# A change to a kernel

A Trainium2 kernel in Tile for eight cores. Each change is traced through the code before it is run; then its result is given, and at the end why.

## The inputs

From the reference program:

~~~python
D_MODEL = 1024
BATCH = 1
SEQ = 512
DEPTH = 1
HEAD_DIM = 64
A_HEADS = 8
A_KV_HEADS = 2
B_HEADS = 8
B_KV_HEADS = 2
WINDOW = 128
BLOCK = 128
GRID_W = 64
ROPE_THETA = 10000.0
N_EXPERTS = 32
TOP_K = 4
D_FF = 1024
MOE_BLOCK = 128
SWIGLU_LIMIT = 7.0
SWIGLU_ALPHA = 1.702
LN_EPS = 1e-5
RMS_EPS = 1e-6
NEG_INF = -1e30
DN_ALPHA = (2.0 * DEPTH) ** 0.25
DN_BETA = (8.0 * DEPTH) ** -0.25
A_Q = A_HEADS * HEAD_DIM
A_KV = A_KV_HEADS * HEAD_DIM
B_Q = B_HEADS * HEAD_DIM
B_KV = B_KV_HEADS * HEAD_DIM
IN_SPLITS = (A_Q, A_KV, A_KV, B_Q, B_KV, B_KV, D_MODEL, D_MODEL)
IN_WIDTH = sum(IN_SPLITS)
IN_OFFSETS = tuple(int(o) for o in np.cumsum(IN_SPLITS)[:-1])
ALIBI_SLOPES = tuple(2.0 ** (-8.0 * (h + 1) / A_HEADS) for h in range(A_HEADS))
kernel_name = "hybrid_window_grid_attn_moe_deepnorm"
~~~

The reference program's inputs, by name, type and shape, before any split over the cores:

~~~text
x: bfloat16 [1, 512, 1024]
ln0_g: bfloat16 [1024]
ln0_b: bfloat16 [1024]
w_in: bfloat16 [1, 1024, 3584]
a_sink: bfloat16 [1, 8]
b_q_norm: bfloat16 [1, 64]
b_k_norm: bfloat16 [1, 64]
w_branch_a: bfloat16 [1, 512, 1024]
w_branch_b: bfloat16 [1, 512, 1024]
w_out: bfloat16 [1, 1024, 1024]
ln1_g: bfloat16 [1, 1024]
ln1_b: bfloat16 [1, 1024]
w_router: bfloat16 [1, 1024, 32]
b_router: bfloat16 [1, 32]
w_gate: bfloat16 [1, 32, 1024, 1024]
b_gate: bfloat16 [1, 32, 1024]
w_up: bfloat16 [1, 32, 1024, 1024]
b_up: bfloat16 [1, 32, 1024]
w_down: bfloat16 [1, 32, 1024, 1024]
b_down: bfloat16 [1, 32, 1024]
ln2_g: bfloat16 [1, 1024]
ln2_b: bfloat16 [1, 1024]
~~~

## The kernel

This version passes the check below. Parts that the changes do not touch are left out, as marked.

~~~python
import numpy as np
import concourse.bass as bass
from concourse import mybir
F32 = mybir.dt.float32
BF = mybir.dt.bfloat16
ALU = mybir.AluOpType
ACTF = mybir.ActivationFunctionType
AX = mybir.AxisListType
CORES = ("core_a", "core_b", "hbm")
GROUP = [list(range(8))]
ALPHA = 2.0 ** 0.25
NEG = -1e30
CAP = 128
def input_shard_spec():
    e = (None, CORES, None, None)
    b = (None, CORES, None)
    return {"w_gate": e, "w_up": e, "w_down": e, "b_gate": b, "b_up": b}
def _tables():
    tok = np.arange(512)
    row, col = tok // 64, tok % 64
    inv = 10000.0 ** (-np.arange(16, dtype=np.float64) * (2.0 / 32))
    ang_r = (row[:, None] * inv[None, :]).reshape(4, 128, 16).transpose(1, 0, 2).reshape(128, 64)
    ang_c = (col[:, None] * inv[None, :])[:128]
    ang = np.concatenate([ang_r, ang_c], 1)
    f32 = np.concatenate([np.cos(ang), np.sin(ang)], 1).astype(np.float32)
    return f32, (2.0 ** -(np.arange(8) + 1.0)).astype(np.float32).reshape(1, 8)
def build(tc, ins, outs):
# ... lines 28 to 37 left out
    cst = es.enter_context(tc.tile_pool(name="cst", bufs=1))
    wpool = es.enter_context(tc.tile_pool(name="wp", bufs=13))
    es_p = ExitStack()
    ps = [es_p.enter_context(tc.tile_pool(name="psA", bufs=1, space=bass.MemoryType.PSUM))]
    nbufs = {"bank": 5, "sm": 2, "o": 1}
    def bank(shape, dt=F32, name="bank", tag="bank"):
        return ps[0].tile(shape, dt, name=name, tag=tag, bufs=nbufs[tag])
    def small(shape, dt=F32, name="small"):
        return bank(shape, dt, name, "sm")
    def unit(name):
        return [wpool.tile([128, 4, 1024], BF, name=f"{name}{i}", tag="unit") for i in range(2)]
# ... lines 49 to 52 left out
    pa1 = es_1.enter_context(tc.tile_pool(name="pa1", bufs=1))
    pa = es_a.enter_context(tc.tile_pool(name="pa", bufs=1))
    xt = pa1.tile([128, 4, 1024], BF, name="xt")
    wi = pa1.tile([128, 8, 640], BF, name="wi")
    x_nat = x.rearrange("(t p) d -> p t d", p=128)
    def wslice(dst0, off, n):
        nc.sync.dma_start(out=wi[:, :, dst0:dst0 + n], in_=w_in[:, :, bass.ds(off, n)])
    tf = cst.tile([128, f32t.shape[1]], F32, name="tf")
    tb = cst.tile([128, 640], BF, name="tb")
    ident, selr, ones, tri, iota = [tb[:, i * 128:(i + 1) * 128] for i in range(5)]
    nc.gpsimd.memset(ones, 1.0)
    nc.gpsimd.affine_select(out=ident, in_=ones, pattern=[[1, 128]], base=0, channel_multiplier=-1, compare_op=ALU.is_equal, fill=0.0)
    gbr = pa1.tile([16, 128], BF, name="gbr")
    gbr1 = pa1.tile([16, 128], BF, name="gbr1")
    grow = pa1.tile([1, 192], BF, name="grow")
    as_row = lambda v: v.rearrange("(o d) -> o d", o=1)
    vecs = [as_row(ins["ln0_g"]), as_row(ins["ln0_b"]), ins["ln1_g"], ins["ln1_b"], ins["ln2_g"], ins["ln2_b"]]
    nc.gpsimd.dma_start(out=gbr[0:8, :], in_=ins["ln0_g"].rearrange("(k p) -> k p", p=128))
    nc.gpsimd.dma_start(out=gbr[8:16, :], in_=ins["ln0_b"].rearrange("(k p) -> k p", p=128))
    for t in range(4):
        (nc.sync if t % 2 else nc.scalar).dma_start(out=xt[:, t, :], in_=x_nat[:, t, :])
    nc.sync.dma_start(out=grow[:, 128:129], in_=ins["a_sink"][0:1, bass.ds(pid, 1)])
    nc.sync.dma_start(out=grow[:, 129:130], in_=slope_d[0:1, bass.ds(pid, 1)])
# ... lines 76 to 85 left out
    biasA = cst.tile([128, 384], BF, name="biasA")
    nc.gpsimd.iota(biasA[:], pattern=[[-1, 384]], base=128, channel_multiplier=1, allow_small_or_imprecise_dtypes=True)
    nc.gpsimd.affine_select(out=selr[0:6, :], in_=ones[0:6, :], pattern=[[0, 128]], base=-4, channel_multiplier=1, compare_op=ALU.is_ge, fill=0.0)
    xo = cst.tile([128, 512], BF, name="xo")
    wr = cst.tile([128, 8, 32], BF, name="wr")
    brow = cst.tile([1, 32], BF, name="brow")
    bdn = cst.tile([32, 1024], BF, name="bdn")
    bgr = cst.tile([64, 128], BF, name="bgr")
    brows = cst.tile([128, 1024], BF, name="brows")
    nc.gpsimd.memset(brows[:], 0.0)
    nc.gpsimd.memset(brows[32:33, :], 1.0)
    vrow = cst.tile([8, 512], BF, name="vrow")
    vb = [cst.tile([128, 512], BF, name=nm_) for nm_ in ("g0b", "b0b", "g1b", "b1b", "g2b", "b2b")]
    g0b, b0b, g1b, b1b, g2b, b2b = vb
    smalls = [(gbr1[0:8, :], ins["ln1_g"].rearrange("o (k p) -> (o k) p", p=128)),
              (gbr1[8:16, :], ins["ln1_b"].rearrange("o (k p) -> (o k) p", p=128)),
              (wr[:], ins["w_router"][0].rearrange("(k p) e -> p k e", p=128))]
    for h in range(2):
        smalls.append((xo[h * 64:(h + 1) * 64, :], x[bass.ds(pid * 64, 64), h * 512:(h + 1) * 512]))
    smalls.append((brow[:], ins["b_router"][:, :]))
    smalls.append((g0b[0:64, :], vecs[0][0:1, 0:512].broadcast_to([64, 512])))
    smalls.append((g0b[64:128, :], vecs[0][0:1, 512:1024].broadcast_to([64, 512])))
    smalls.append((b0b[0:64, :], vecs[1][0:1, 0:512].broadcast_to([64, 512])))
    smalls.append((b0b[64:128, :], vecs[1][0:1, 512:1024].broadcast_to([64, 512])))
    for n_ in range(2, 6):
        smalls.append((vrow[2 * n_ - 4:2 * n_ - 2, :], vecs[n_].rearrange("o (h f) -> (o h) f", h=2)))
    for i, nm in enumerate(("b_gate", "b_up")):
        smalls.append((bgr[i * 32:(i + 1) * 32, :], ins[nm][0].rearrange("e (f p) -> (e f) p", p=128)))
    smalls.append((brows[0:4, :], ins["b_up"][0]))
    smalls.append((bdn[:], ins["b_down"][0]))
    chain = []
    def stream(dst, src):
        d = nc.sync.dma_start(out=dst, in_=src)
        n_ = len(chain)
        depth = 8 if n_ < 18 else 4 if n_ < 76 else 6
        if len(chain) >= depth:
            tc.add_manual_dep(d.ins, chain[-depth].ins.name,
                              mybir.DependencyInfo(mybir.DependencyClass.Sync, mybir.DependencyReason.DATA),
                              reason="bounded backlog")
        chain.append(d)
        for _ in range(min(len(smalls), 1 if len(chain) % 5 else 2)):
            dst_, src_ = smalls.pop(0)
            nc.sync.dma_start(out=dst_, in_=src_)
    def stream_mat(dst, m):
        v = m.rearrange("(k p) n -> p k n", p=128)
        for k in range(8):
            stream(dst[k // 4][:, k % 4, :], v[:, k, :])
    wb = unit("wb")
    for h, nm in ((0, "w_branch_a"), (1, "w_branch_b")):
        v = ins[nm][0].rearrange("(s p) n -> p s n", p=64)
        for q in range(4):
            stream(wb[q // 2][h * 64:(h + 1) * 64, 2 * (q % 2):2 * (q % 2) + 2, :], v[:, 2 * q:2 * q + 2, :])
# ... lines 138 to 140 left out
    seltw = cst.tile([128, 256], BF, name="seltw")
    selt = seltw[:].rearrange("p (t m) -> p t m", t=4)
    hmf = cst.tile([128, 2, 64], F32, name="hmf")
    halfm = hmf[:].rearrange("p a b -> p (a b)")
    idf = cst.tile([128, 128], F32, name="idf")
    identf = idf[:]
    mhalf = cst.tile([128, 8], F32, name="mhalf")
    nc.vector.memset(mhalf[:], -0.5)
    def rsqrt(o, v, n):
        nc.gpsimd.tensor_tensor(out=o, in0=v, in1=mhalf[:, 0:n], op=ALU.pow)
    xT = pa.tile([128, 8, 512], BF, name="xT")
    st6 = pa1.tile([128, 4, 2, 6], F32, name="st6")
    mv = pa1.tile([128, 4, 2], F32, name="mv")
    gcf = cst.tile([128, 4, 8], F32, name="gcf")
    gb4 = cst.tile([128, 8, 4], BF, name="gb4")
    nat = pa.tile([128, 4, 6, 64], BF, name="nat")
    kA = pa.tile([128, 512], BF, name="kA")
    nc.gpsimd.memset(nat[:, :, 5, :], 0.0)
    nc.gpsimd.memset(kA[64:128, :], 0.0)
    warm = cst.tile([1, 8], F32, name="warm")
# ... lines 161 to 163 left out
    def warm_pe(n):
        for _ in range(n):
            tc.keep_in_program_order(nc.tensor.matmul(heat0[:], lhsT=ones, rhs=ones.unsqueeze(1).broadcast_to([128, 4, 128]), start=True, stop=True))
    warm_pe(7)
    for t in range(4):
        tp = bank([128, 8, 128], BF, name="tp")
        for k in range(8):
            tc.keep_in_program_order(nc.tensor.transpose(tp[:, k, :], xt[:, t, k * 128:(k + 1) * 128], ident))
        nc.scalar.copy(out=xT[:, :, t * 128:(t + 1) * 128], in_=tp[:])
        for h in range(2):
            nc.vector.bn_stats(out=st6[:, t, h, :], in_=xt[:, t, h * 512:(h + 1) * 512])
    gps = small([128, 4, 8], BF, name="gps")
    gpv = gps[:].rearrange("p a k -> p (a k)")
    nc.tensor.transpose(gpv[:, 0:16], gbr[:], ident[0:16, 0:16])
    nc.vector.tensor_copy(out=gcf[:, 0:2], in_=gps[:, 0:2])
    for a in range(2):
        nc.vector.tensor_copy(out=gb4[:, :, 2 * a:2 * a + 2], in_=gps[:, a, :].unsqueeze(2).broadcast_to([128, 8, 2]))
    nc.tensor.matmul(gqs[:], lhsT=ones[0:1, :], rhs=grow[:, 0:128], start=True, stop=True)
    warm_pe(6)
    gqk = pa1.tile([128, 2, 64], F32, name="gqk")
# ... lines 184 to 186 left out
    rstd = pa.tile([128, 4], F32, name="rstd")
    vep = pa1.tile([128, 4], F32, name="vep")
    sv = pa1.tile([128, 4, 3], F32, name="sv")
    nc.vector.tensor_scalar(out=vep[:], in0=mv[:, :, 1], scalar1=1e-5, scalar2=None, op0=ALU.add)
    nc.vector.tensor_scalar(out=sv[:, :, 0], in0=mv[:, :, 0], scalar1=-1.0, scalar2=None, op0=ALU.mult)
    wp_ = pa.tile([128, 8, 640], BF, name="wpr")
    wl = pa.tile([128, 8, 128], BF, name="wl")
# ... lines 194 to 198 left out
    st6r = pa1.tile([128, 4, 3, 2], BF, name="st6r")
# ... lines 200 to 203 left out
    shi = pa.tile([4, 640], BF, name="shi")
    slo = pa.tile([4, 640], BF, name="slo")
    def fold_act(c0, c1):
        for k in range(8):
            nc.scalar.activation(wp_[:, k, c0:c1], wi[:, k, c0:c1], ACTF.Copy, scale=gcf[:, 0, k:k + 1])
    def colsum(c0, c1):
        sA = small([4, 512], name="sA")
        n = c1 - c0
        for k in range(8):
            nc.tensor.matmul(sA[:, 0:n], lhsT=gb4[:, k, :], rhs=wi[:, k, c0:c1], start=(k == 0), stop=(k == 7))
        nc.scalar.copy(out=shi[:, c0:c1], in_=sA[:, 0:n])
        nc.vector.tensor_sub(out=slo[:, c0:c1], in0=sA[:, 0:n], in1=shi[:, c0:c1])
# ... lines 216 to 218 left out
    for k in range(8):
        for t in range(4):
            nc.tensor.matmul(pns[t // 2][:, t % 2, :], lhsT=xT[:, k, t * 128:(t + 1) * 128], rhs=wp_[:, k, 0:256], start=(k == 0 and t % 2 == 0), stop=False)
    skp = small([128, 2], name="skp")
    nc.tensor.matmul(skp[:], lhsT=ones[0:1, :], rhs=grow[:, 128:130], start=True, stop=True)
    skc = cst.tile([128, 2], F32, name="skc")
    nc.vector.tensor_copy(out=skc[:], in_=skp[:])
    nsk = cst.tile([128, 2], F32, name="nsk")
# ... lines 227 to 231 left out
    for t in range(4):
        tc.keep_in_program_order(nc.tensor.transpose(rp[:, t * 128:(t + 1) * 128], st6r[:, t].rearrange("p a b -> p (a b)"), ident))
    rows = pa.tile([6, 512], BF, name="rows")
    nc.scalar.copy(out=rows[:], in_=rp[:])
    for k in range(8):
        for t in range(4):
            nc.tensor.matmul(pns[t // 2][:, t % 2, 0:128], lhsT=xT[:, k, t * 128:(t + 1) * 128], rhs=wl[:, k, :], start=False, stop=False)
    for t in range(4):
        for sx in (shi, slo):
            nc.tensor.matmul(pns[t // 2][:, t % 2, :], lhsT=rows[0:4, t * 128:(t + 1) * 128], rhs=sx[:, 0:256], start=False, stop=(sx is slo and t % 2 == 1))
    cosG = pa.tile([128, 4, 2, 64], F32, name="cosG")
    sinG = pa.tile([128, 4, 2, 64], F32, name="sinG")
    gsw = pa1.tile([128, 2, 64], F32, name="gsw")
    gv = gqk[:].rearrange("p q (b s j) -> p (q b) s j", s=2, j=16)
    gw = gsw[:].rearrange("p q (b s j) -> p (q b) s j", s=2, j=16)
    nc.gpsimd.tensor_scalar(out=gw[:, :, 0, :], in0=gv[:, :, 1, :], scalar1=-1.0, scalar2=None, op0=ALU.mult)
    nc.gpsimd.tensor_copy(out=gw[:, :, 1, :], in_=gv[:, :, 0, :])
    for i in range(2):
        for tg, gsrc, dst in ((trig[0], gqk, cosG), (trig[1], gsw, sinG)):
            for b in range(2):
                if b == 0:
                    tv = tg[:, 0:64].rearrange("p (t j) -> p t j", t=4).unsqueeze(2).broadcast_to([128, 4, 2, 16])
                else:
                    tv = tg[:, 64:80].unsqueeze(1).unsqueeze(1).broadcast_to([128, 4, 2, 16])
                gb_ = gsrc[:, i, b * 32:(b + 1) * 32].rearrange("p (s j) -> p s j", s=2).unsqueeze(1).broadcast_to([128, 4, 2, 16])
                nc.gpsimd.tensor_mul(out=dst[:, :, i, b * 32:(b + 1) * 32].rearrange("p t (s j) -> p t s j", s=2), in0=tv, in1=gb_)
    nc.gpsimd.affine_select(out=biasA[:], in_=biasA[:], pattern=[[1, 384]], base=0, channel_multiplier=-1, compare_op=ALU.is_ge, fill=NEG)
    nc.gpsimd.affine_select(out=biasA[:], in_=biasA[:], pattern=[[-1, 384]], base=256, channel_multiplier=1, compare_op=ALU.is_ge, fill=NEG)
    nc.gpsimd.tensor_tensor(out=hmf[:, 0], in0=ident[:, 0:64], in1=ident[:, 64:128], op=ALU.add)
    nc.gpsimd.tensor_scalar(out=hmf[:, 0], in0=hmf[:, 0], scalar1=1.0 / 1024, scalar2=None, op0=ALU.mult)
    nc.gpsimd.tensor_copy(out=hmf[:, 1], in_=hmf[:, 0])
    nc.gpsimd.tensor_copy(out=identf, in_=ident)
    def spread(i, dst):
        bp = bank([128, 512], name="bp")
        for h in range(2):
            nc.tensor.matmul(bp[h * 64:(h + 1) * 64, :], lhsT=ident[0:8, 2 * i - 4 + h:2 * i - 3 + h].broadcast_to([8, 64]), rhs=vrow[:], start=True, stop=True)
        nc.scalar.copy(out=dst[:], in_=bp[:])
    gps1 = small([128, 2, 8], BF, name="gps1")
    nc.tensor.transpose(gps1[:].rearrange("p a k -> p (a k)"), gbr1[:], ident[0:16, 0:16])
    nc.vector.tensor_copy(out=gcf[:, 2:4], in_=gps1[:])
    wrf = cst.tile([128, 8, 2, 32], F32, name="wrf")
    onesf = cst.tile([128, 128], F32, name="onesf")
    nc.gpsimd.memset(onesf[:], 1.0)
    epsr = cst.tile([1, 2, 2], F32, name="epsr")
    nc.gpsimd.memset(epsr[:], 0.0)
    nc.gpsimd.memset(epsr[:, 0, 1:2], 1e-5)
    nc.gpsimd.memset(epsr[:, 1, 1:2], 4e-5)
    for i in range(2):
        nc.gpsimd.tensor_mul(out=wrf[:, :, i, :], in0=wr[:], in1=gcf[:, 2 + i, :].unsqueeze(2).broadcast_to([128, 8, 32]))
    pa2 = es_a.enter_context(tc.tile_pool(name="pa2", bufs=1, reuse_waits="tile"))
    R = pa.tile([128, 512], F32, name="R")
    Rp = small([128, 512], name="Rp")
    nc.tensor.matmul(Rp[:], lhsT=selr[0:6, :], rhs=rows[:], start=True, stop=True)
    colsum(256, 384)
    vt = pa.tile([128, 4, 128], BF, name="vt")
    sq = pa.tile([128, 4, 2, 64], F32, name="sq")
    ms = pa.tile([128, 4, 2], F32, name="ms")
    fs = pa.tile([128, 4, 2], F32, name="fs")
    t1 = pa.tile([128, 4, 128], F32, name="t1")
    t2 = pa.tile([128, 4, 128], F32, name="t2")
    qk = pa.tile([128, 4, 2, 64], F32, name="qk", tag="sq")
    for hh in range(2):
        hs = slice(hh * 2, hh * 2 + 2)
# ... lines 295 to 299 left out
        t2v = t2[:, hs].rearrange("p t (b s j) -> p t b s j", s=2, j=16)
        for s in range(2):
            nc.vector.tensor_mul(out=t2v[:, :, :, s, :], in0=pqv[:, :, :, 1 - s, :], in1=sg[:, :, :, s, :])
        if hh == 0:
            nc.scalar.copy(out=R[:], in_=Rp[:])
    rsb = rstd[:].unsqueeze(2).broadcast_to([128, 4, 2])
    nc.vector.reduce_sum(out=ms[:], in_=sq[:], axis=AX.X)
    nc.vector.tensor_mul(out=ms[:], in0=ms[:], in1=rsb)
    nc.vector.tensor_mul(out=ms[:], in0=ms[:], in1=rsb)
    nc.vector.tensor_scalar(out=ms[:], in0=ms[:], scalar1=1.0 / 64, scalar2=1e-6, op0=ALU.mult, op1=ALU.add)
    rsqrt(fs[:].rearrange("p a b -> p (a b)"), ms[:].rearrange("p a b -> p (a b)"), 8)
    nc.vector.tensor_add(out=t1[:], in0=t1[:], in1=t2[:])
    for t in range(4):
        nc.scalar.activation(vt[:, t, :], pns[t // 2][:, t % 2, 128:256], ACTF.Identity, scale=rstd[:, t:t + 1])
    qkA = pa.tile([128, 512], BF, name="qkA")
    def colproj(c0):
        pt = bank([128, 512], name="pt")
        for k in range(8):
            nc.tensor.matmul(pt[:], lhsT=wp_[:, k, c0:c0 + 128], rhs=xT[:, k, :], start=(k == 0), stop=False)
        for sx in (shi, slo):
            nc.tensor.matmul(pt[:], lhsT=sx[:, c0:c0 + 128], rhs=rows[0:4, :], start=False, stop=(sx is slo))
        return pt
    pA = colproj(256)
    nc.vector.scalar_tensor_tensor(out=qkA[:], in0=pA[:], scalar=0.125, in1=R[:], op0=ALU.mult, op1=ALU.mult)
    nc.vector.tensor_mul(out=kA[0:64, :], in0=pA[64:128, :], in1=R[64:128, :])
    def stats(nm, me, nq, ei):
        pm = bank([128, 2], name="pm")
        nc.tensor.matmul(pm[:], lhsT=onesf[0:1, :], rhs=epsr[:, ei, :], start=True, stop=False)
        for q in range(nq):
            nc.tensor.matmul(pm[:], lhsT=halfm, rhs=me[:, q, :], start=False, stop=(q == nq - 1))
        nmu = cst.tile([128, 1], F32, name=nm + "nmu")
        var = cst.tile([128, 1], F32, name=nm + "var")
        rr = cst.tile([128, 1], F32, name=nm + "rr")
        nc.vector.tensor_scalar(out=nmu[:], in0=pm[:, 0:1], scalar1=-1.0, scalar2=None, op0=ALU.mult)
        nc.vector.scalar_tensor_tensor(out=var[:], in0=nmu[:], scalar=pm[:, 0:1], in1=pm[:, 1:2], op0=ALU.mult, op1=ALU.add)
        rsqrt(rr[:], var[:], 1)
        return nmu, rr
    me0 = cst.tile([128, 1, 2], F32, name="me0")
    xoj = cst.tile([128, 512], BF, name="xoj", tag="sqj2")
    xoq = cst.tile([128, 512], BF, name="xoq", tag="sqj")
    tc.keep_in_program_order(nc.scalar.activation(xoj[:], xo[:], ACTF.Identity, accum_out=me0[:, 0, 0:1]))
    tc.keep_in_program_order(nc.scalar.activation(xoq[:], xo[:], ACTF.Square, accum_out=me0[:, 0, 1:2]))
    nmu0, rr0 = stats("l0", me0, 1, 0)
    h0a = cst.tile([128, 512], F32, name="h0a", tag="ha")
    nc.gpsimd.tensor_scalar(out=h0a[:], in0=xo[:], scalar1=nmu0[:, 0:1], scalar2=rr0[:, 0:1], op0=ALU.add, op1=ALU.mult)
    nc.gpsimd.affine_select(out=tri, in_=ones, pattern=[[1, 128]], base=0, channel_multiplier=-1, compare_op=ALU.is_gt, fill=0.0)
    nc.gpsimd.iota(iota, pattern=[[1, 128]], base=0, channel_multiplier=0, allow_small_or_imprecise_dtypes=True)
    nc.gpsimd.memset(seltw[:], 0.0)
    o_ps = bank([128, 512], name="o_ps", tag="o")
    order = [("A", 0), ("A", 1), ("A", 2), ("A", 3), ("B", 0), ("B", 1), ("B", 2), ("B", 3)]
    sc_of = {}
    wsc = []
    def span(kind, t):
        if kind == "B":
            return 0, 4
        return max(t - 1, 0), min(t + 2, 4)
    def scores(i):
# ... lines 357 to 359 left out
        if kind == "B":
            nc.tensor.matmul(sc[:], lhsT=qT[:, t * 128:(t + 1) * 128], rhs=kT[:], start=True, stop=False)
            nc.tensor.matmul(sc[:], lhsT=qlT[:, t * 128:(t + 1) * 128], rhs=kT[:], start=False, stop=True)
        else:
            n = (k1 - k0) * 128
            off = (k0 - (t - 1)) * 128
            nc.tensor.matmul(sc[:, 0:n], lhsT=qkA[:, t * 128:(t + 1) * 128], rhs=kA[:, k0 * 128:k1 * 128], start=True, stop=False)
            nc.tensor.matmul(sc[:, 0:n], lhsT=ident, rhs=biasA[:, off:off + n], start=False, stop=True)
        sc_of[i] = sc
    soft = {}
    def attend1(i):
# ... lines 371 to 373 left out
        nm = pa2.tile([128, 1], F32, name="nm", bufs=4)
        mx = pa2.tile([128, 1], F32, name="mx", bufs=4)
        nc.vector.reduce_max(out=mx[:], in_=sc[:, 0:n], axis=AX.X)
        if kind == "A":
            nc.vector.tensor_scalar(out=nm[:], in0=mx[:], scalar1=-1.0, scalar2=nsink, op0=ALU.mult, op1=ALU.min)
        else:
            nc.vector.tensor_scalar(out=nm[:], in0=mx[:], scalar1=-1.0, scalar2=None, op0=ALU.mult)
        pr = wsc[0][:, b3, :]
        sm = pa2.tile([128, 1], F32, name="sm", bufs=4)
        nc.scalar.activation(pr[:, 0:n], sc[:, 0:n], ACTF.Exp, bias=nm[:, 0:1], accum_out=sm[:, 0:1])
        if kind == "A":
            es_ = pa2.tile([128, 1], F32, name="es_", bufs=2)
            nc.scalar.activation(es_[:], sink, ACTF.Exp, bias=nm[:, 0:1])
        soft[i] = (pr, sm, es_ if kind == "A" else None)
    def attend2(i):
        kind, t = order[i]
# ... lines 390 to 396 left out
        ri = pa2.tile([128, 1], F32, name="ri", bufs=4)
# ... lines 398 to 400 left out
        for j in range(nk):
            nc.tensor.transpose(pT[:, j, :], pn_[:, j * 128:(j + 1) * 128], ident)
        nc.scalar.copy(out=pS[:, 0:nk, :], in_=pT[:, 0:nk, :])
        c0 = 0 if kind == "A" else 64
        for j in range(nk):
            nc.tensor.matmul(o_ps[c0:c0 + 64, t * 128:(t + 1) * 128], lhsT=vt[:, k0 + j, c0:c0 + 64], rhs=pS[:, j, :], start=(j == 0), stop=(j == nk - 1))
    scx = pa1.tile([128, 4, 1024], BF, name="scx", tag="xt")
    gat = scx[:, 0, :].rearrange("p (i f) -> p i f", i=2)
    grecv = scx[:, 1, :].rearrange("p (r i f) -> p r i f", r=8, i=2)
    def gate(i):
        pg = colproj(384 + 128 * i)
        gt = pa2.tile([128, 512], F32, name="gt", tag="gt", bufs=2)
        nc.vector.tensor_mul(out=gt[:], in0=pg[:], in1=R[:])
        return gt
# ... lines 415 to 418 left out
    wsc.append(pa1.tile([128, 10, 512], BF, name="wsc", tag="wi"))
    nc.vector.tensor_mul(out=fs[:], in0=fs[:], in1=rsb)
    nc.vector.tensor_scalar(out=fs[:, :, 0], in0=fs[:, :, 0], scalar1=0.125, scalar2=None, op0=ALU.mult)
    nc.vector.tensor_mul(out=qk[:].rearrange("p t q d -> p (t q) d"), in0=t1[:].rearrange("p t (q d) -> p (t q) d", q=2),
                         in1=fs[:].rearrange("p t q -> p (t q)").unsqueeze(2).broadcast_to([128, 8, 64]))
    nc.scalar.copy(out=nat[:, :, 0:2, :], in_=qk[:, :, 0, :].unsqueeze(2).broadcast_to([128, 4, 2, 64]))
    nc.scalar.copy(out=nat[:, :, 2, :], in_=qk[:, :, 1, :])
    nc.vector.tensor_sub(out=nat[:, :, 4, :], in0=qk[:, :, 0, :], in1=nat[:, :, 0, :])
# ... lines 427 to 435 left out
    for i, (c, nm_) in enumerate(((0, "qT"), (2, "kT"), (4, "qlT"))):
        tq = tqA[:, i, :] if i < 2 else tqB[:]
        for t in range(4):
            nc.tensor.transpose(tq[:, t * 128:(t + 1) * 128], nat[:, t, c:c + 2, :].rearrange("p c d -> p (c d)"), ident)
        tl = pa.tile([128, 512], BF, name=nm_)
        (nc.scalar.copy if i != 1 else nc.vector.tensor_copy)(out=tl[:], in_=tq)
        qkT.append(tl)
    qT, kT, qlT = qkT
    gts.append(gate(1))
    attend1(2)
    attend2(1)
# ... lines 447 to 462 left out
    oT = scx[:, 2, 0:512]
    nc.vector.tensor_copy(out=oT[:, 0:384], in_=o_ps[:, 0:384])
    with tc.collective(replica_groups=GROUP, shared_outs=[grecv], sems=1, stream="g") as cc:
        inc = 0
        for i in range(2):
            inc += cc.remote_dma_broadcast_einops(grecv[:, :, i, :], gat[:, i, :], remote_sem=cc.sems[0], rearrange="R p (S f) -> S p R f")
        cc.wait_inc(cc.sems[0], inc, acquire=[grecv])
    attend2(7)
    orecv = scx[:, 2, 512:1024].rearrange("p (r f) -> p r f", r=8)
    nc.vector.tensor_copy(out=oT[:, 384:512], in_=o_ps[:, 384:512])
    with tc.collective(replica_groups=GROUP, shared_outs=[orecv], sems=1, stream="o") as cc:
        inc = cc.remote_dma_broadcast_einops(orecv, oT, remote_sem=cc.sems[0], rearrange="R p (S f) -> S p R f")
        cc.wait_inc(cc.sems[0], inc, acquire=[orecv])
    qs = [slice(q * 256, q * 256 + 256) for q in range(2)]
    def add_stats(nm, dst, ops, ei):
        me = cst.tile([128, 2, 2], F32, name=nm + "me")
        sqj = cst.tile([128, 512], BF, name=nm + "sq", tag="sqj")
        for q in range(2):
            in0, sc_, in1 = ops(qs[q])
            nc.vector.scalar_tensor_tensor(out=dst[:, qs[q]], in0=in0, scalar=sc_, in1=in1, op0=ALU.mult, op1=ALU.add, accum_out=me[:, q, 0:1])
            nc.scalar.activation(sqj[:, qs[q]], dst[:, qs[q]], ACTF.Square, accum_out=me[:, q, 1:2])
        return me
    nc.gpsimd.tensor_mul(out=h0a[:], in0=h0a[:], in1=g0b[:])
    nc.gpsimd.tensor_add(out=h0a[:], in0=h0a[:], in1=b0b[:])
    heat0 = bank([128, 512], name="heat0")
    for i in range(6):
        tc.keep_in_program_order(nc.tensor.matmul(heat0[:], lhsT=ident, rhs=wb[0][:, 0, 0:512], start=True, stop=True))
    gvs = grecv.rearrange("p r i f -> p (r i) f")
    mer = scx[:, 3, 0:512].rearrange("p (n f) -> p n f", n=8)
    for a_, w_ in ((0, 4), (4, 2), (6, 2)):
        brA = bank([128, w_, 64], name="brA")
        brB = bank([128, w_, 64], name="brB")
        for n in range(w_):
            ncol = slice((a_ + n) * 128, (a_ + n + 1) * 128)
            for s in range(8):
                tc.keep_in_program_order(nc.tensor.matmul(brA[:, n, :], lhsT=wb[s // 4][0:64, s % 4, ncol], rhs=orecv[0:64, s, :], start=(s == 0), stop=(s == 7)))
                tc.keep_in_program_order(nc.tensor.matmul(brB[:, n, :], lhsT=wb[s // 4][64:128, s % 4, ncol], rhs=orecv[64:128, s, :], start=(s == 0), stop=(s == 7)))
        m1 = pa2.tile([128, w_, 64], F32, name="m1", tag="m1", bufs=2)
        m2_ = pa2.tile([128, w_, 64], F32, name="m2_", tag="m2", bufs=2)
        nc.vector.scalar_tensor_tensor(out=m1[:], in0=gvs[:, a_:a_ + w_, :], scalar=1.0, in1=brA[:], op0=ALU.add, op1=ALU.mult)
        nc.vector.scalar_tensor_tensor(out=m2_[:], in0=gvs[:, 8 + a_:8 + a_ + w_, :], scalar=1.0, in1=brB[:], op0=ALU.add, op1=ALU.mult)
        nc.vector.tensor_add(out=mer[:, a_:a_ + w_, :], in0=m1[:], in1=m2_[:])
    mix = bank([128, 512], name="mix")
    for k in range(8):
        for h in range(2):
            tc.keep_in_program_order(nc.tensor.matmul(mix[h * 64:(h + 1) * 64, :], lhsT=mer[:, k, :], rhs=wo[k // 4][:, k % 4, h * 512:(h + 1) * 512], start=(k == 0), stop=(k == 7)))
    scp = bank([64, 2, 32], name="scp")
    for k in range(8):
        tc.keep_in_program_order(nc.tensor.matmul(scp[:].rearrange("p i e -> p (i e)"), lhsT=onesf[:, 0:64], rhs=wrf[:, k].rearrange("p i e -> p (i e)"), start=(k == 0), stop=False))
    tc.keep_in_program_order(nc.tensor.matmul(scp[:, 1, :], lhsT=ones[0:1, 0:64], rhs=brow[:], start=False, stop=True))
    rsc = cst.tile([64, 2, 32], F32, name="rsc")
    pre = pa2.tile([128, 512], F32, name="pre")
    me1 = add_stats("l1", pre, lambda c: (h0a[:, c], 2.0 * ALPHA, mix[:, c]), 1)
    ht = [bank([128, 2, 128], name=f"ht{i}") for i in range(2)]
    for j in range(4):
        tc.keep_in_program_order(nc.tensor.transpose(ht[j // 2][:, j % 2, :], pre[:, j * 128:(j + 1) * 128], identf))
    nmu1, rr1 = stats("l1", me1, 2, 1)
    hT = pa2.tile([128, 4, 128], F32, name="hT", tag="gt", bufs=2)
    nc.vector.tensor_copy(out=hT[:, 0:2], in_=ht[0][:])
    nc.scalar.copy(out=hT[:, 2:4], in_=ht[1][:])
    nc.scalar.copy(out=rsc[:], in_=scp[:])
    spread(2, g1b)
    spread(3, b1b)
    h1 = cst.tile([128, 512], F32, name="h1")
    h1b = cst.tile([128, 512], BF, name="h1b")
    nc.vector.scalar_tensor_tensor(out=h1[:], in0=pre[:], scalar=nmu1[:, 0:1], in1=g1b[:], op0=ALU.add, op1=ALU.mult)
    lg = bank([64, 32], name="lg")
    for h in range(2):
        for j in range(4):
            nc.tensor.matmul(lg[:], lhsT=hT[:, j, h * 64:(h + 1) * 64], rhs=wrf[:, h * 4 + j, 0, :], start=(h == 0 and j == 0), stop=(h == 1 and j == 3))
    lgs = cst.tile([64, 32], F32, name="lgs")
    tc.keep_in_program_order(nc.vector.scalar_tensor_tensor(out=lgs[:], in0=rsc[:, 0, :], scalar=nmu1[0:64, 0:1], in1=lg[:], op0=ALU.mult, op1=ALU.add))
    tc.keep_in_program_order(nc.vector.scalar_tensor_tensor(out=lgs[:], in0=lgs[:], scalar=rr1[0:64, 0:1], in1=rsc[:, 1, :], op0=ALU.mult, op1=ALU.add))
    es_p.close()
    ps[0] = es.enter_context(tc.tile_pool(name="psB", bufs=1, space=bass.MemoryType.PSUM))
    nbufs["bank"] = 8
    es_a.close()
    es_1.close()
    pb = es.enter_context(tc.tile_pool(name="pb", bufs=1, reuse_waits="tile"))
    xs = pb.tile([128, 4, 8, 128], BF, name="xs")
    h1all = pb.tile([128, 4, 1024], BF, name="h1all")
    cx = pb.tile([128, 4, 4], F32, name="cx")
    rsr = [pb.tile([128, 4, 512], BF, name=f"rsr{h}") for h in range(2)]
    top = cst.tile([64, 8], F32, name="top")
    tc.keep_in_program_order(nc.vector.max(out=top[:], in_=lgs[:]))
    ntop = cst.tile([64, 1], F32, name="ntop")
    tc.keep_in_program_order(nc.vector.tensor_scalar(out=ntop[:], in0=top[:, 0:1], scalar1=-1.0, scalar2=None, op0=ALU.mult))
    ex = cst.tile([64, 32], F32, name="ex")
    nc.scalar.activation(ex[:], lgs[:], ACTF.Exp, bias=ntop[:, 0:1])
    tc.keep_in_program_order(nc.vector.scalar_tensor_tensor(out=h1b[:], in0=h1[:], scalar=rr1[:, 0:1], in1=b1b[:], op0=ALU.mult, op1=ALU.add))
    exm = cst.tile([64, 32], F32, name="exm")
    esum = cst.tile([64, 1], F32, name="esum")
    nc.vector.scalar_tensor_tensor(out=exm[:], in0=lgs[:], scalar=top[:, 3:4], in1=ex[:], op0=ALU.is_ge, op1=ALU.mult, accum_out=esum[:, 0:1])
    nc.vector.reciprocal(out=esum[:], in_=esum[:])
    comb = cst.tile([64, 32], F32, name="comb")
    nc.vector.tensor_scalar(out=comb[:], in0=exm[:], scalar1=esum[:, 0:1], scalar2=None, op0=ALU.mult)
    with tc.collective(replica_groups=GROUP, shared_outs=[cx[:]], sems=1, stream="c") as cc:
# ... lines 560 to 569 left out
    ctb = cst.tile([32, 64], BF, name="ctb")
    nc.scalar.copy(out=ctb[:], in_=ctp[:])
    h1a = cst.tile([128, 512], F32, name="h1a", tag="ha")
    tc.keep_in_program_order(nc.vector.scalar_tensor_tensor(out=h1[:], in0=h1[:], scalar=rr1[:, 0:1], in1=b1b[:], op0=ALU.mult, op1=ALU.add))
    nc.scalar.mul(h1a[:], h1[:], ALPHA)
    gu = [[pb.tile([128, 8, 128], BF, name=f"gu{i}{b}") for b in range(2)] for i in range(2)]
    sgs = [pb.tile([128, 8, 128], BF, name=f"sg{b}") for b in range(2)]
    tc.keep_in_program_order(nc.scalar.activation(warm[:], mhalf[0:1, :], ACTF.Sigmoid))
    yTs = [pb.tile([128, 4, 128], BF, name=f"yT{h}") for h in range(2)]
    for h in range(2):
        tc.keep_in_program_order(nc.gpsimd.memset(yTs[h][:], 0.0))
    for b in range(2):
        tc.keep_in_program_order(nc.gpsimd.memset(sgs[b][:], 0.0))
        for i in range(2):
            tc.keep_in_program_order(nc.vector.memset(gu[i][b][:], 0.0))
    s16 = pb.tile([128, 16], F32, name="s16")
    tc.keep_in_program_order(nc.vector.reduce_sum(out=s16[:], in_=ident.rearrange("p (b j) -> p j b", j=16), axis=AX.X))
    tc.keep_in_program_order(nc.vector.tensor_copy(out=seltw[:, 0:240].rearrange("p (t m) -> p t m", t=3)[:, :, 0:16], in_=s16[:].unsqueeze(1).broadcast_to([128, 3, 16])))
    tc.keep_in_program_order(nc.vector.tensor_copy(out=seltw[:, 240:256], in_=s16[:]))
    onehot = pb.tile([128, 4, 128], BF, name="onehot")
    tc.keep_in_program_order(nc.gpsimd.tensor_copy(out=onehot[:], in_=ident[:, 0:4].unsqueeze(2).broadcast_to([128, 4, 128])))
    tc.keep_in_program_order(nc.gpsimd.memset(onehot[32:33, :, :], 1.0))
    heat = bank([128, 512], name="heat")
    spread(4, g2b)
    spread(5, b2b)
    for i in range(4):
        nc.tensor.matmul(heat[:], lhsT=ident, rhs=g1b[:], start=True, stop=True)
    msk = pb.tile([128, 4, 4], BF, name="msk")
    nc.vector.tensor_scalar(out=msk[:], in0=cx[:], scalar1=0.0, scalar2=None, op0=ALU.is_gt)
    rk = bank([128, 20], name="rk")
    fl = lambda a: a.rearrange("p t e -> p (t e)")
    nc.tensor.matmul(rk[:, 0:16], lhsT=tri, rhs=fl(msk[:]), start=True, stop=False)
    for t in range(3):
        nc.tensor.matmul(rk[:, 4 * t + 4:16].rearrange("p (t e) -> p t e", e=4), lhsT=ones, rhs=msk[:, t, :].unsqueeze(1).broadcast_to([128, 3 - t, 4]), start=False, stop=(t == 2))
    for t in range(4):
        nc.tensor.matmul(rk[:, 16:20], lhsT=ones, rhs=msk[:, t, :], start=(t == 0), stop=(t == 3))
    for i in range(2):
        tc.keep_in_program_order(nc.tensor.matmul(heat[:], lhsT=tri, rhs=g1b[:], start=True, stop=True))
    cnt = pb.tile([1, 5], mybir.dt.int32, name="cnt")
    nc.vector.tensor_scalar(out=cnt[:, 0:4], in0=rk[0:1, 16:20], scalar1=1.0, scalar2=float(CAP), op0=ALU.max, op1=ALU.min)
    nc.vector.reduce_max(out=cnt[:, 4:5], in_=rk[0:1, 16:20], axis=AX.X)
    rnk = pb.tile([128, 4, 4], F32, name="rnk")
    bigm = pb.tile([128, 4, 4], F32, name="bigm")
# ... lines 613 to 615 left out
    sel = [pb.tile([128, 4, 128], BF, name=f"sel{t}") for t in range(4)]
# ... lines 617 to 622 left out
    for eng in engs:
        for e in range(4):
            shp[eng, e] = eng.shape_register(e)
        pat = [[(1, ns[e])] if eng is nc.tensor else [(1, ns[e]), (128, 4)] for e in range(4)]
        eng.move_shape([shp[eng, e] for e in range(4)], pat)
    shp1 = [nc.vector.shape_register(4 + e) for e in range(4)]
    nc.vector.move_shape(shp1, [[(1, ns[e])] for e in range(4)])
    top_cnt = nc.values_load(cnt[0:1, 4:5], min_val=0, max_val=512)
    dyn = lambda eng, e, ap: ap.shape_from_register(shp[eng, e])
    cxh = pb.tile([128, 2, 4, 4], BF, name="cxh")
    cxb, cxl = cxh[:, 0], cxh[:, 1]
    nc.vector.tensor_copy(out=cxb, in_=cx[:])
    nc.vector.tensor_sub(out=cxl, in0=cx[:], in1=cxb)
    def gather(es_):
        for k4, e in [(a, b) for a in range(2) for b in es_]:
            px = bank([128, 4, 128], name="px")
            for k in range(4):
                kk = k4 * 4 + k
                for t in range(4):
                    nc.tensor.matmul(dyn(nc.tensor, e, px[:, k, :]), lhsT=h1all[:, t, kk * 128:(kk + 1) * 128], rhs=dyn(nc.tensor, e, sel[t][:, e, :]), start=(t == 0), stop=(t == 3))
            o_ = xs[:, e, k4 * 4:k4 * 4 + 4, :]
            if k4:
                nc.scalar.activation(dyn(nc.scalar, e, o_), dyn(nc.scalar, e, px[:]), ACTF.Copy)
            else:
                nc.vector.tensor_copy(out=dyn(nc.vector, e, o_), in_=dyn(nc.vector, e, px[:]))
    wsl = pb.tile([128, 4], F32, name="wsl")
    def slot_weights():
        wps = bank([128, 4, 2], name="wps")
        for e in range(4):
            for t in range(4):
                nc.tensor.matmul(wps[:, e, :], lhsT=sel[t][:, e, :], rhs=cxh[:, :, t, e], start=(t == 0), stop=(t == 3))
        nc.vector.reduce_sum(out=wsl[:], in_=wps[:], axis=AX.X)
    selT = pb.tile([128, 4, 4, 128], BF, name="selT")
    bgf = cst.tile([128, 2, 4, 8], F32, name="bgf")
    bgp = bank([128, 64], BF, name="bgp")
    nc.tensor.transpose(bgp[:], bgr[:], ident[0:64, 0:64])
    nc.vector.tensor_copy(out=bgf[:].rearrange("p i e f -> p (i e f)"), in_=bgp[:])
    ys = pb.tile([128, 4, 1024], BF, name="ys")
    part = pb.tile([128, 4, 1024], BF, name="part", tag="xs")
    pacc = pb.tile([128, 4, 1024], BF, name="pacc")
    acts, downs = {}, {}
    def load_gu(e):
        wg, wu = unit(f"wg{e}"), unit(f"wu{e}")
        stream_mat(wg, ins["w_gate"][0, e])
        stream_mat(wu, ins["w_up"][0, e])
        return wg, wu
    def load_d(e):
        wd = unit(f"wd{e}")
        v = ins["w_down"][0, e].rearrange("(k p) n -> p k n", p=128)
        if e < 3:
            stream_mat(wd, ins["w_down"][0, e])
            downs[e] = lambda f, h: wd[f // 4][:, f % 4, h * 512:(h + 1) * 512]
        else:
            hv = [w_[:].rearrange("p k n -> p (k n)").rearrange("p (f n) -> p f n", f=8) for w_ in wd]
            for h in range(2):
                for q in range(4):
                    stream(hv[h][:, 2 * q:2 * q + 2, :], v[:, 2 * q:2 * q + 2, h * 512:(h + 1) * 512])
            downs[e] = lambda f, h: hv[h][:, f, :]
    dv1 = lambda e, ap: ap.shape_from_register(shp1[e])
    def proj(e, i, w_, f4):
        pg = bank([128, 4, 128], name="pg")
        for f in range(4):
            ff = f4 * 4 + f
            fs_ = slice(ff * 128, (ff + 1) * 128)
            if i:
                nc.tensor.matmul(dyn(nc.tensor, e, pg[:, f, :]), lhsT=brows[:, fs_], rhs=dyn(nc.tensor, e, onehot[:, e, :]), start=True, stop=False)
            for k in range(8):
                nc.tensor.matmul(dyn(nc.tensor, e, pg[:, f, :]), lhsT=w_[k // 4][:, k % 4, fs_],
                                 rhs=dyn(nc.tensor, e, xs[:, e, k, :]), start=(i == 0 and k == 0), stop=(k == 7))
        return pg
    def gate(e, wg):
# ... lines 694 to 705 left out
    def up(e, wu):
        uc, sg = gu[1][e % 2], acts[e]
        at = pb.tile([128, 8, 128], BF, name="at", bufs=2)
        for f4 in range(2):
            fs_ = slice(f4 * 4, f4 * 4 + 4)
            pg = proj(e, 1, wu, f4)
            nc.vector.tensor_scalar(out=dyn(nc.vector, e, uc[:, fs_]), in0=dyn(nc.vector, e, pg[:]), scalar1=8.0, scalar2=-6.0, op0=ALU.min, op1=ALU.max)
            nc.vector.tensor_mul(out=at[:, fs_], in0=uc[:, fs_], in1=sg[:, fs_])
        acts[e] = at
    def gate_up(e):
        wg, wu = load_gu(e)
        gate(e, wg)
        up(e, wu)
    def down(e, h, py, fs_):
        for f in fs_:
            tc.keep_in_program_order(nc.tensor.matmul(py[:], lhsT=acts[e][:, f, :], rhs=downs[e](f, h), start=(f == 0), stop=(f == 7)))
        if 7 in fs_:
            nc.scalar.activation(ys[:, e, h * 512:(h + 1) * 512], py[:], ACTF.Identity, scale=wsl[:, e:e + 1])
    def down_t(e, h):
        pyT = bank([128, 4, 128], name="pyT")
        for nb in range(4):
            for f in range(8):
                nc.tensor.matmul(dyn(nc.tensor, e, pyT[:, nb, :]), lhsT=downs[e](f, h)[:, nb * 128:(nb + 1) * 128],
                                 rhs=dyn(nc.tensor, e, acts[e][:, f, :]), start=(f == 0), stop=(f == 7))
        if h:
            nc.scalar.activation(dyn(nc.scalar, e, yTs[h][:]), dyn(nc.scalar, e, pyT[:]), ACTF.Copy)
        else:
            nc.vector.tensor_copy(out=dyn(nc.vector, e, yTs[h][:]), in_=dyn(nc.vector, e, pyT[:]))
    def turn(e, h):
        py = bank([128, 4, 128], BF, name="py")
        for nb in range(4):
            nc.tensor.transpose(py[:, nb, :], yTs[h][:, nb, :], ident)
        nc.scalar.activation(ys[:, e, h * 512:(h + 1) * 512], py[:].rearrange("p a b -> p (a b)"), ACTF.Identity, scale=wsl[:, e:e + 1])
    def transp(e):
        pt_ = bank([128, 4, 128], BF, name="pt_")
        for t in range(4):
            nc.tensor.transpose(pt_[:, t, :], sel[t][:, e, :], ident)
        nc.scalar.copy(out=selT[:, e], in_=pt_[:])
    def combine(es_, h, dst, prev):
        hs = slice(h * 512, (h + 1) * 512)
        pos = [bank([128, 512], name=f"po{t}") for t in range(4)]
        for e in es_:
            for t in range(4):
                first = e == es_[0]
                if prev is not None and t % 2:
                    nc.tensor.matmul(pos[t][:], lhsT=ident, rhs=prev[:, t, hs], start=True, stop=False)
                    first = False
                mm = nc.tensor.matmul(pos[t][:], lhsT=selT[:, e, t, :], rhs=ys[:, e, hs], start=first, stop=(e == es_[-1]))
                if prev is not None:
                    tc.keep_in_program_order(mm)
        for t in range(4):
            po = pos[t]
            if t % 2:
                nc.scalar.copy(out=dst[:, t, hs], in_=po[:])
            elif prev is None:
                nc.vector.tensor_copy(out=dst[:, t, hs], in_=po[:])
            else:
                nc.vector.tensor_add(out=dst[:, t, hs], in0=po[:], in1=prev[:, t, hs])
    gather((0, 1))
# ... lines 765 to 801 left out
    tmp = pb.tile([128, 8, 128], BF, name="tmp", tag="at", bufs=2)
    rsh = pb.tile([128, 4], F32, name="rsh")
    ycf = pb.tile([128, 1024], F32, name="ycf", tag="fin")
    wsc1 = pb.tile([128, 1], F32, name="wsc1")
    cwe = pb.tile([128, 2, 4], BF, name="cwe")
    bge = pb.tile([128, 2, 8], F32, name="bge")
    with tc.If(top_cnt > CAP):
        with tc.For_i(0, 4, 1) as e:
# ... lines 810 to 814 left out
            with tc.For_i(0, (top_cnt - 1) // CAP, 1):
# ... lines 816 to 819 left out
                for t in range(4):
                    nc.tensor.matmul(wp1[:], lhsT=sc_sel[:, t, :], rhs=cwe[:, 0, t:t + 1], start=(t == 0), stop=False)
                    nc.tensor.matmul(wp1[:], lhsT=sc_sel[:, t, :], rhs=cwe[:, 1, t:t + 1], start=False, stop=(t == 3))
                nc.vector.tensor_copy(out=wsc1[:], in_=wp1[:])
                with tc.For_i(0, 8, 1) as k:
# ... lines 825 to 829 left out
                for t in range(4):
                    nc.tensor.transpose(pt_[:, t, :], sc_sel[:, t, :], ident)
                nc.scalar.copy(out=sc_selT, in_=pt_[:])
                nc.vector.memset(ycf[:], 0.0)
                with tc.For_i(0, 8, 1) as f:
# ... lines 835 to 847 left out
                    for h in range(2):
                        hs = slice(h * 512, (h + 1) * 512)
                        py = bank([128, 512], name="py")
                        nc.tensor.matmul(py[:], lhsT=tmp[:, 3, :], rhs=wdb[:, hs], start=True, stop=True)
                        nc.vector.tensor_add(out=ycf[:, hs], in0=py[:], in1=ycf[:, hs])
                nc.scalar.activation(yc, ycf[:], ACTF.Identity, scale=wsc1[:, 0:1])
                with tc.For_i(0, 4, 1) as t:
                    for h in range(2):
                        hs = slice(h * 512, (h + 1) * 512)
                        po = bank([128, 512], name="po")
                        nc.tensor.matmul(po[:], lhsT=sc_selT[:, bass.ds(t, 1), :].rearrange("p o m -> p (o m)"), rhs=yc[:, hs], start=True, stop=True)
                        pv = pacc[:, bass.ds(t, 1), hs].rearrange("p o m -> p (o m)")
                        nc.vector.tensor_add(out=pv, in0=po[:], in1=pv)
    down(3, 1, py3[1], range(8))
    def reduce_scatter(h, c0, c1):
        dst = rsr[h][:, :, c0:c1]
        with tc.collective(replica_groups=GROUP, shared_outs=[dst], sems=1, stream=f"r{h}{c0}") as cc:
            inc = cc.remote_dma_broadcast_einops(dst, part[:, :, h * 512 + c0:h * 512 + c1], remote_sem=cc.sems[0],
                                                 rearrange="R (S p) t f -> S (R p) t f", sizes={"p": 16})
            cc.wait_inc(cc.sems[0], inc, acquire=[dst])
    for h in range(2):
        combine((3,), h, part, pacc)
        step = 256 if h else 512
        for c in range(0, 512, step):
            reduce_scatter(h, c, c + step)
    acc = [bank([128, 256], name=f"acc{q}") for q in range(2)]
    for h in range(2):
        hs = slice(h * 64, (h + 1) * 64)
        for q in range(2):
            cs = slice(q * 256, (q + 1) * 256)
            nc.tensor.matmul(acc[q][hs, :], lhsT=ctb[:], rhs=bdn[:, h * 512 + q * 256:h * 512 + (q + 1) * 256], start=True, stop=False)
            for t in range(4):
                nc.tensor.matmul(acc[q][hs, :], lhsT=selt[:, t, :], rhs=rsr[h][:, t, cs], start=False, stop=(t == 3))
    fin = pb.tile([128, 1024], F32, name="fin", tag="fin")[:, 0:512]
    me2 = add_stats("l2", fin, lambda c: (acc[c.start // 256][:], 1.0, h1a[:, c]), 0)
    nmu2, rr2 = stats("l2", me2, 2, 0)
    fo = pb.tile([128, 512], BF, name="fo")
# ... lines 885 to 887 left out
    ev = pb.tile([128, 8, 512], BF, name="ev", tag="h1all")
# ... lines 889 to 898 left out
def kernel(tc, ins, outs):
    build(tc, ins, outs)
~~~

## The check

Each version is built for the chip and then run in the instruction-level simulator with its race detector on. The run must end, and the outputs must be finite and agree with the reference within bounds. A version can fail by a data race, a semaphore race, a deadlock, NaN or inf, wrong values, a read of memory that it has not written, or a refusal by the build. The simulator fills memory that was never written with NaN and refuses most reads of bytes that still belong to an earlier tile. Tile gives a tile its slot at its first write; tiles of one tag take their slots in the order in which the code first writes them, while other ready work may be reordered; a deadlock over slots is found when the kernel is built. The race detector takes semaphore waits and drains, with what follows from them, as order. Queue order serves between TensorE's matmuls and transposes, except in the row-tile case below; on another engine it does not order a compute instruction's write after an earlier compute instruction's read, whatever the distance. It also counts as data races, when nothing orders them, two engines on one PSUM bank and 32-partition quadrant, reads included; two matmuls from different row tiles of one tiling mode into one bank and quadrant; and two Pool instructions in which different Q7 cores both read or both write the same 16 partitions, the cores being counted from each operand's start partition. A wait on an engine's compute instruction covers its earlier compute instructions. Most reads of SBUF or PSUM bytes last written under another tensor's name are refused, padding included.

## Change 1, to the kernel above

~~~diff
--- before.py
+++ after.py
@@ -264,7 +264,9 @@
     def spread(i, dst):
         bp = bank([128, 512], name="bp")
         for h in range(2):
-            nc.tensor.matmul(bp[h * 64:(h + 1) * 64, :], lhsT=ident[0:8, 2 * i - 4 + h:2 * i - 3 + h].broadcast_to([8, 64]), rhs=vrow[:], start=True, stop=True)
+            mm = (nc.tensor.matmul(bp[h * 64:(h + 1) * 64, :], lhsT=ident[0:8, 2 * i - 4 + h:2 * i - 3 + h].broadcast_to([8, 64]), rhs=vrow[:], start=True, stop=True))
+            if i < 4:
+                tc.keep_in_program_order(mm)
         nc.scalar.copy(out=dst[:], in_=bp[:])
     gps1 = small([128, 2, 8], BF, name="gps1")
     nc.tensor.transpose(gps1[:].rearrange("p a k -> p (a k)"), gbr1[:], ident[0:16, 0:16])
@@ -324,9 +326,10 @@
     nc.vector.tensor_mul(out=kA[0:64, :], in0=pA[64:128, :], in1=R[64:128, :])
     def stats(nm, me, nq, ei):
         pm = bank([128, 2], name="pm")
-        nc.tensor.matmul(pm[:], lhsT=onesf[0:1, :], rhs=epsr[:, ei, :], start=True, stop=False)
+        pin = tc.keep_in_program_order if nm == "l1" else lambda i: i
+        pin(nc.tensor.matmul(pm[:], lhsT=onesf[0:1, :], rhs=epsr[:, ei, :], start=True, stop=False))
         for q in range(nq):
-            nc.tensor.matmul(pm[:], lhsT=halfm, rhs=me[:, q, :], start=False, stop=(q == nq - 1))
+            pin(nc.tensor.matmul(pm[:], lhsT=halfm, rhs=me[:, q, :], start=False, stop=(q == nq - 1)))
         nmu = cst.tile([128, 1], F32, name=nm + "nmu")
         var = cst.tile([128, 1], F32, name=nm + "var")
         rr = cst.tile([128, 1], F32, name=nm + "rr")
@@ -487,6 +490,8 @@
     heat0 = bank([128, 512], name="heat0")
     for i in range(6):
         tc.keep_in_program_order(nc.tensor.matmul(heat0[:], lhsT=ident, rhs=wb[0][:, 0, 0:512], start=True, stop=True))
+    spread(2, g1b)
+    spread(3, b1b)
     gvs = grecv.rearrange("p r i f -> p (r i) f")
     mer = scx[:, 3, 0:512].rearrange("p (n f) -> p n f", n=8)
     for a_, w_ in ((0, 4), (4, 2), (6, 2)):
@@ -521,15 +526,13 @@
     nc.vector.tensor_copy(out=hT[:, 0:2], in_=ht[0][:])
     nc.scalar.copy(out=hT[:, 2:4], in_=ht[1][:])
     nc.scalar.copy(out=rsc[:], in_=scp[:])
-    spread(2, g1b)
-    spread(3, b1b)
     h1 = cst.tile([128, 512], F32, name="h1")
     h1b = cst.tile([128, 512], BF, name="h1b")
     nc.vector.scalar_tensor_tensor(out=h1[:], in0=pre[:], scalar=nmu1[:, 0:1], in1=g1b[:], op0=ALU.add, op1=ALU.mult)
     lg = bank([64, 32], name="lg")
-    for h in range(2):
-        for j in range(4):
-            nc.tensor.matmul(lg[:], lhsT=hT[:, j, h * 64:(h + 1) * 64], rhs=wrf[:, h * 4 + j, 0, :], start=(h == 0 and j == 0), stop=(h == 1 and j == 3))
+    for j in range(4):
+        for h in range(2):
+            tc.keep_in_program_order(nc.tensor.matmul(lg[:], lhsT=hT[:, j, h * 64:(h + 1) * 64], rhs=wrf[:, h * 4 + j, 0, :], start=(h == 0 and j == 0), stop=(h == 1 and j == 3)))
     lgs = cst.tile([64, 32], F32, name="lgs")
     tc.keep_in_program_order(nc.vector.scalar_tensor_tensor(out=lgs[:], in0=rsc[:, 0, :], scalar=nmu1[0:64, 0:1], in1=lg[:], op0=ALU.mult, op1=ALU.add))
     tc.keep_in_program_order(nc.vector.scalar_tensor_tensor(out=lgs[:], in0=lgs[:], scalar=rr1[0:64, 0:1], in1=rsc[:, 1, :], op0=ALU.mult, op1=ALU.add))
~~~

### Trace

1. The diff, hunk by hunk.
 - `spread`: each matmul is bound to `mm` and pinned with `tc.keep_in_program_order` when `i < 4`. It touches PSUM tag "bank" (tile `bp`), `ident` and `vrow`.
 - `stats`: `pin` is the pinning call for "l1" and the identity lambda otherwise. It touches tile `pm`, tag "bank".
 - `spread(2, g1b)` and `spread(3, b1b)` are added after the six `heat0` matmuls.
 - The same two calls are removed after the copy into `rsc`.
 - The `lg` loops are interchanged (j outside, h inside) and their matmuls pinned. `lg` also has tag "bank".

2. Operands of the moved `spread`. For i=2 the columns of `ident[0:8, ...]` are 0 (h=0) and 1 (h=1); for i=3 they are 2 and 3. `rhs=vrow[:]` reads all eight rows, so an unwritten row would be a read of memory that it has not written, even against a zero weight. The writers are `smalls.append((vrow[2 * n_ - 4:2 * n_ - 2, :], ...))` for n_ = 2..5, giving rows 0:2, 2:4, 4:6 and 6:8. All eight rows are covered.

3. Are those DMAs issued in the code before the new position? `smalls` holds 18 entries: 2 for `gbr1`, 1 `wr`, 2 `xo`, 1 `brow`, 4 for `g0b`/`b0b`, 4 `vrow`, 2 `bgr`, `brows`, `bdn`. The `vrow` entries are the 11th to 14th. The eight `wb` streams pop 1,1,1,1,2,1,1,1 = 9, so they fall short of `vrow`. The rest leave during later streams; the `wo` load lies in lines left out (138 to 140 or elsewhere before its use). What decides is the text between new and old position: it is printed in full, from `heat0` to the `rsc` copy, and holds no `stream` call and no pop. `wo` itself is read by `mix` in that stretch, so its streams precede it. Whatever had written `vrow` before the old position is therefore also earlier than the new one. Tile tracks the read after write and makes the matmul wait on the DMA.

4. Destinations. `g1b` and `b1b` are bufs=1 tiles of `cst`, whole [128, 512], written only by `nc.scalar.copy(out=dst[:], in_=bp[:])`; the `smalls` entries name `g0b` and `b0b`, not these. Nobody reads them between the two positions: the readers are `h1`, `h1b` and later `heat`. Writing earlier destroys nothing, and the later readers have a tracked dependency on the copy.

5. Legality and banks. `bp` is [128, 512] F32, 2048 bytes, one bank. The h=0 matmul writes partitions 0 to 63, the h=1 matmul 64 to 127. Both operands start at partition 0, so both are row tile 0 with separate column halves: the row-tile rule is not met. Each has `start=True`; as the Trainium skill's PSUM page states, that clears written-bits for the bank over the quadrants written, here quadrants 0-1 and then 2-3, so neither spoils the other. The scalar copy reads after both, and the next tile in that bank waits for the release.

6. Slots of tag "bank", five of them. New order of first writes: `heat0`, `bp`(2), `bp`(3), `brA`, `brB` (width 4), `brA`, `brB`, `brA`, `brB`, `mix`, `scp`, `ht0`, `ht1`, `pm`, `lg`. Can a pinned matmul wait for a slot that only a later pinned matmul frees? `heat0` has no reader and is free after its sixth matmul. The two `bp` free after scalar copies needing only their own matmuls. The sixth tile, the second `brA`, can take `heat0`'s bank. The second `brB` waits for a `bp` copy at most. The third `brA`/`brB` pair needs further releases: the other `bp` copy and the first pair's `m1`/`m2_` reads, which depend on `grecv` and finished matmuls. No edge runs forward.

7. The tail. `mix`, `scp`, `ht0`, `ht1`, `pm` are five tiles, and `lg` is a sixth. `mix` is held until `add_stats` has read both halves; `pm` needs `me1`, which comes from those same reads and the two Squares. `ht0` and `ht1` leave through the copies into `hT`, and `scp` through the copy into `rsc`. None of these needs an `lg` matmul. Since `pm` is completed only after `me1` is whole, `mix` has had its last vector read by then, and `lg` finds a bank. Earlier banks for `ht0`, `ht1` and `pm` come from the third `brA`/`brB` pair, whose readers feed `mer` ahead of `mix`. That cycle does not form.

8. Pinned order on TensorE: the `ht` transposes, the `pm` matmul with `onesf`, the two with `me[:, q, :]`, then `lg`. Could `me1` depend on something pinned after it? Its inputs are `mix`, `h0a` and the junk tile of tag "sqj", whose predecessor `xoq` is an early scalar write. `h0a` takes Pool multiplies by `g0b`/`b0b`. Nothing there looks forward. For `lg`, `hT` has tag "gt" with bufs=2; its slot waits on the readers of an earlier `gt` tile. Part of `gate` and its consumers is left out; the `hT` allocation and its position are unchanged, and the only fresh wait is on `pm`, just shown to complete. `stats("l0")` gets the lambda, leaving that call as it stood.

9. Does the interchange break accumulation? First trip j=0, h=0: `start` true, weights `hT[:, 0, 0:64]`, `wrf[:, 0, 0, :]`. Second, j=0, h=1: `hT[:, 0, 64:128]`, `wrf[:, 4, 0, :]`, both flags false. Middle, j=2, h=0: `wrf[:, 2, 0, :]`. Last, j=3, h=1: `wrf[:, 7, 0, :]`, `stop` true. The start is first, the stop last, and the same eight products are summed, with only fp32 order changed. All are K=128 into a [64, 32] output. `lg` has its own bank, so no other start clears its bits.

10. Neighbours of removed and added code. With the old spreads gone, `h1` still waits on `g1b`'s copy through its operand. On ScalarE the two copies now sit in code after attention's activations; they are unpinned and need only `bp`. Each `bp` owns its bank, and the scalar copy reads it after both matmuls. No manual semaphore or collective is touched, and no SBUF allocation grows. `spread(4, ...)` and `spread(5, ...)` skip the pin and use psB.

11. Forecast. No fault was found. The riskiest new access is the early pinned read of `vrow` together with the two extra `bp` banks ahead of the `brA`/`brB` chain. The former is closed by the absence of any `stream` between the positions, so the same DMA writes precede it; the latter by `nc.scalar.copy(out=dst[:], in_=bp[:])`, which frees each bank without later TensorE work. The version is expected to pass.

Verdict before the run: it passes the check (chance of passing: 91 in 100).

### Result

The version passed the check.

## Why change 1 passed

A near version deadlocked:

~~~text
concourse.bass_interp.DeadlockException: Deadlock detected!
Tile wu21_1818 (needed by I-1831, InstDMACopy from kernel.py::118) is waiting for a slot of tag 'unit' of pool 'wp' (bufs=13); all of that tag's slots are held by wd00_1737, wd01_1738, wg00_1293, wg01_1294, wg10_1560, wg11_1561, wg20_1815, wg21_1816, wu00_1295, wu01_1296, wu10_1562, wu11_1563, wu20_1817.
If the tiles on a line above must be live at the same time, raise bufs= for their tag or give some of them another tag.
Core 0, ins I-1009, InstMatmult from kernel.py::327 deadlocked waiting for instruction I-1011, InstMatmult from kernel.py::329 to start in instruction I-1009
[cut]
~~~

From that version to this one:

~~~diff
--- before.py
+++ after.py
@@ -265,5 +265,7 @@
         bp = bank([128, 512], name="bp")
         for h in range(2):
-            tc.keep_in_program_order(nc.tensor.matmul(bp[h * 64:(h + 1) * 64, :], lhsT=ident[0:8, 2 * i - 4 + h:2 * i - 3 + h].broadcast_to([8, 64]), rhs=vrow[:], start=True, stop=True))
+            mm = (nc.tensor.matmul(bp[h * 64:(h + 1) * 64, :], lhsT=ident[0:8, 2 * i - 4 + h:2 * i - 3 + h].broadcast_to([8, 64]), rhs=vrow[:], start=True, stop=True))
+            if i < 4:
+                tc.keep_in_program_order(mm)
         nc.scalar.copy(out=dst[:], in_=bp[:])
     gps1 = small([128, 2, 8], BF, name="gps1")
@@ -325,10 +327,8 @@
     def stats(nm, me, nq, ei):
         pm = bank([128, 2], name="pm")
-        mms = [nc.tensor.matmul(pm[:], lhsT=onesf[0:1, :], rhs=epsr[:, ei, :], start=True, stop=False)]
+        pin = tc.keep_in_program_order if nm == "l1" else lambda i: i
+        pin(nc.tensor.matmul(pm[:], lhsT=onesf[0:1, :], rhs=epsr[:, ei, :], start=True, stop=False))
         for q in range(nq):
-            mms.append(nc.tensor.matmul(pm[:], lhsT=halfm, rhs=me[:, q, :], start=False, stop=(q == nq - 1)))
-        if nm == "l1":
-            for mm in mms:
-                tc.keep_in_program_order(mm)
+            pin(nc.tensor.matmul(pm[:], lhsT=halfm, rhs=me[:, q, :], start=False, stop=(q == nq - 1)))
         nmu = cst.tile([128, 1], F32, name=nm + "nmu")
         var = cst.tile([128, 1], F32, name=nm + "var")
~~~

The place where it could most easily have broken is the pinning of the three `pm` matmuls in `stats("l1", me1, 2, 1)`. They are one accumulation group on TensorE: `onesf` with `start=True`, then two `halfm` matmuls. The passing version writes `pin(nc.tensor.matmul(...))`, so each call is pinned as it is issued, in the order onesf, q=0, q=1.

The near version first collected all three in `mms` and only then looped `tc.keep_in_program_order(mm)`. Its message names this group: I-1009, the `mms = [...]` matmul, waits for I-1011, the `mms.append` matmul, to start. With `nq` = 2, I-1009 to I-1011 fit the three calls. So the first matmul waited for the last, which accumulates after it. How the late call makes that edge is not printed; likely it ties the instruction to what has already been issued by then.

The 'unit' line, `wu21_1818` waiting with 13 slots held, is likely a consequence: TensorE stalled, so the weight units were not released. The message gives only the wait; the lines that differ tie it to the late pinning. The other hunk, which leaves `spread(4, ...)` and `spread(5, ...)` unpinned, touches only matmuls issued after this group, and the message does not name them.

The moved `spread` reads `vrow`, whose `smalls` writes no `stream` call between the two positions changes, and each `bp` is freed by `nc.scalar.copy(out=dst[:], in_=bp[:])`.

The trace in hindsight. The forecast was right, but step 8, which lists the pinned order, never tested when each pin is called; that was the risk the near version met. Steps 6 and 7 closed the slot risk.

Step 7 is false in "`ht0`, `ht1` and `pm` come from the third `brA`/`brB` pair": two banks cannot serve three tiles. Counting five slots from `heat0`, reused in turn, `ht0` takes the second `brB`, and `ht1` and `pm` the third pair.

Step 8 is false in "Pool multiplies by `g0b`/`b0b`": `b0b` enters by `tensor_add`.

Steps 3 and 8 lean partly on left-out lines (the `wo` load, `gate`). The pass settles the slot doubts at the build and the ordering doubts for the simulator only; a run on a chip is not run.

To carry over. When matmuls of one accumulation group are pinned with `tc.keep_in_program_order`, check that each is pinned as it is issued and not in a loop after the whole group has been issued.
